# A change to a kernel

A Trainium2 kernel in raw Bass. Each change is traced through the code before it is run; then its result is given, and at the end why.

## The inputs

From the reference program:

~~~python
D_MODEL = 1024
BATCH = 1
SEQ = 128
DEPTH = 2
DEC_BATCH = 1
DEC_SEQ = 512
PAST_LEN = 128
GRID_W = 64
N_HEADS = 8
QK_NOPE = 64
QK_ROPE = 32
V_DIM = 64
Q_RANK = 384
KV_RANK = 256
ROPE_BASE = 10000.0
Q_BLOCK = 128
HY_WIDTH = 512
HY_ORDER = 2
HY_BANDS = 16
HY_EMB = 1 + 2 * HY_BANDS
HY_HIDDEN = 64
SHORT_K = 3
P_HEADS = 8
N_KEYS = 128
N_EXPERTS = N_KEYS * N_KEYS
KEY_DIM = 256
KEY_HALF = KEY_DIM // 2
P_TOPK = 16
TOK_BLOCK = 128
IN_COLS = Q_RANK + KV_RANK + QK_ROPE + (HY_ORDER + 1) * HY_WIDTH + 2 * D_MODEL
EPS = 1e-6
kernel_name = 'hybrid_mla_hyena_peer_diffusion_step'
_drawn_inputs = setup_inputs
def setup_inputs(seed: int = 0) -> dict:
    key = jax.random.key(seed)
    ks = iter(jax.random.split(key, 40))
    def nrm(shape, s):
        return jax.random.normal(next(ks), shape, jnp.float32) * s
    D = D_MODEL
    return {
        'x_prompt': nrm((BATCH, SEQ, D), 1.0),
        'x_sample': nrm((DEC_BATCH, DEC_SEQ, D), 1.0),
        'cache_ckv': nrm((DEC_BATCH, DEPTH, PAST_LEN, KV_RANK), 1.0),
        'cache_krope': nrm((DEC_BATCH, DEPTH, PAST_LEN, QK_ROPE), 1.0),
        'c': nrm((DEC_BATCH, D), 1.0),
        'c_ctx': nrm((D,), 1.0),
        'w_ada': nrm((DEPTH, D, 6 * D), 0.5 * D ** -0.5),
        'b_ada': nrm((DEPTH, 6 * D), 0.01),
        'norm_mix': 1.0 + nrm((DEPTH, D), 0.02),
        'norm_ffn': 1.0 + nrm((DEPTH, D), 0.02),
        'w_in': nrm((DEPTH, D, IN_COLS), D ** -0.5),
        'q_norm': 1.0 + nrm((DEPTH, Q_RANK), 0.02),
        'kv_norm': 1.0 + nrm((DEPTH, KV_RANK), 0.02),
        'w_uq': nrm((DEPTH, Q_RANK, N_HEADS * (QK_NOPE + QK_ROPE)), Q_RANK ** -0.5),
        'w_ukv': nrm((DEPTH, KV_RANK, N_HEADS * (QK_NOPE + V_DIM)), KV_RANK ** -0.5),
        'w_oa': nrm((DEPTH, N_HEADS * V_DIM, D), (N_HEADS * V_DIM) ** -0.5),
        'w_ob': nrm((DEPTH, HY_WIDTH, D), HY_WIDTH ** -0.5),
        'w_out': nrm((DEPTH, D, D), D ** -0.5),
        'hy_conv_w': nrm((DEPTH, SHORT_K, (HY_ORDER + 1) * HY_WIDTH), SHORT_K ** -0.5),
        'hy_conv_b': nrm((DEPTH, (HY_ORDER + 1) * HY_WIDTH), 0.01),
        'hy_w1': nrm((DEPTH, HY_EMB, HY_HIDDEN), HY_EMB ** -0.5),
        'hy_b1': nrm((DEPTH, HY_HIDDEN), 0.1),
        'hy_w2': nrm((DEPTH, HY_HIDDEN, HY_HIDDEN), HY_HIDDEN ** -0.5),
        'hy_b2': nrm((DEPTH, HY_HIDDEN), 0.1),
        'hy_w3': nrm((DEPTH, HY_HIDDEN, HY_ORDER * 2 * HY_WIDTH), 0.1 * HY_HIDDEN ** -0.5),
        'hy_decay': jax.random.uniform(next(ks), (DEPTH, HY_ORDER, 2, HY_WIDTH), jnp.float32, 1.0, 10.0),
        'hy_bias': nrm((DEPTH, HY_ORDER, HY_WIDTH), 0.1),
        'peer_wq': nrm((DEPTH, D, P_HEADS * KEY_DIM), D ** -0.5),
        'peer_keys': nrm((DEPTH, P_HEADS, 2, N_KEYS, KEY_HALF), KEY_HALF ** -0.5),
        'peer_u': nrm((DEPTH, N_EXPERTS, D), D ** -0.5),
        'peer_v': nrm((DEPTH, N_EXPERTS, D), P_HEADS ** -0.5),
        'final_norm': 1.0 + nrm((D,), 0.02),
    }
def setup_inputs(seed=0):
    import zlib
    import numpy as np
    out = dict(_drawn_inputs(seed))
    spreads = {}
    factors = {'cache_ckv': 5.988,
     'cache_krope': 8.0,
     'b_ada': 3.922,
     'norm_mix': 2.967,
     'norm_ffn': 4.453,
     'q_norm': 8.0,
     'kv_norm': 2.831,
     'hy_conv_b': 6.536,
     'final_norm': 2.899}
    for name, (base, spread) in spreads.items():
        noise = np.random.default_rng([zlib.crc32(name.encode()), seed]).standard_normal(out[name].shape)
        drawn = base * np.exp(spread * noise) if base else spread * noise
        out[name] = __import__('jax').numpy.asarray(drawn.astype(out[name].dtype))
    for name, factor in factors.items():
        out[name] = (out[name] * factor).astype(out[name].dtype)
    return out
~~~

## The kernel

This version passes the check below. Parts that the changes do not touch are left out, as marked.

~~~python
import math
from contextlib import ExitStack
from itertools import chain, islice
import concourse.bass as bass
import numpy as np
from concourse import mybir
D, KD = 1024, 8
DEPTH, SEQ, DEC_SEQ, PAST, GRID_W = 2, 128, 512, 128, 64
NH, NOPE, ROPE, VD, QR, KVR = 8, 64, 32, 64, 384, 256
HQ = NOPE + ROPE
HYW, HID, EMB, BANDS = 512, 64, 33, 16
PH, NK, TOPK = 8, 128, 16
NHP = 2 * PH
# ... lines 14 to 17 left out
TILES = (SEQ + DEC_SEQ) // 128
# ... lines 19 to 51 left out
class Group:
    def __init__(self, name):
        self.name, self.latent = name, name == "s"
        self.t0, self.nt, self.nk, self.gi = (1, 4, 5, 1) if self.latent else (0, 1, 1, 0)
# ... lines 56 to 63 left out
        if self.latent:
            self.o = dict(xn=0, cqraw=0, kvraw=1536, cqn=2688, ckvn=4224, qT=0, KT=4096, V=9216, prob=11776, probT=13056,
                          attn=14336, cqnT=9216, ckvT=11776, q_tm=13056, rope=14592,
# ... lines 67 to 69 left out
        else:
            self.o = dict(xn=0, cqraw=1024, kvraw=1408, cqn=1696, ckvn=2080, qT=3744, KT=4768, V=5792, prob=6304, probT=6560,
                          attn=6816, cqnT=2336, ckvT=2720, q_tm=2976, rope=0,
# ... lines 73 to 76 left out
    def lo(self, i):
        return i % 4 if self.latent else 2 + i % 3
# ... lines 79 to 88 left out
    def out_bank(self, q):
        return q % 8 if self.latent else 2 + q % 6
    def totals(self):
        nt, nk, kp, N = self.nt, self.nk, len(self.k_pieces), self.nt * NH
        nc = 3 + self.ckv_banks + self.kr_banks
        return dict(
            ss1=nt, xn=nt, tr1=8, hT1=8, qkv_ps=2 * nt, qkv_raw=2 * nt, ss_qkv=2 * nt, cn=nt, trc=nc, cT=nc, q_ps=nt, q_tm=nt,
            q_rope=nt if self.latent else 0, trq=2 * nt, qT=2 * nt, k_ps=kp, kT=kp, v_ps=nk, v=nk, s_ps=N, smax=N, prob=N,
            trp=N, pT=N, o_ps=N, attn=nt, tra=nt, aT=nt, hyc_ps=12, hyc_mid=12, hyc=12, tru=2 * nt, u=2 * nt,
            **({} if self.latent else dict(f_ps=2, f_red=2, f=2, h_ps=4, win=4, wh=4, sd=2, K_ps=4, K=4, bias0=2)),
            U_ps=2 * self.ny, ub=4 if self.latent else 0, uo=4 if self.latent else 0, Ym=4 if self.latent else 2, Yc=2 * self.ny,
            y_ps=8, y=8, mg_ps=32 - 3 * EARLY * self.latent, **{n: EARLY * self.latent for n in ("ea_th", "ea", "eb_ps", "eb_th")},
            ea_ps=2 * EARLY * self.latent, th=16 - 2 * EARLY * self.latent, mm=8, mg=8, dgr=4, row_ps=8, row=8, out_ps=4 * nt, r2=4 * nt, xadd=4 * nt,
            ss2=nt, h2=nt, tr2=8, hT2=8, **{n: NHP * len(self.parts) for n in ("qh_ps", "qh", "sc_ps", "sc")}, ctx=32 if self.latent else 0,
            state=0 if self.latent else 32)
    def pace(self):
        nt, k = self.nt, self.T / 512
        at = [20 * k] + [10] * nt + [15] + [8] * nt + [8, 10] + [4.5] * (NH * nt) + [10] + [8 * k + 2] * (6 if self.latent else 12)
# ... lines 107 to 113 left out
DENSE = [(layer, g) for layer in range(DEPTH) for g in GR]
ADA_FIRST = 9
ADA_PIECES = DEPTH * 24
def starts():
    out, at = [], {n: 0 for n in GR[0].totals()}
# ... lines 119 to 123 left out
START = starts()
def weight_loads():
    out = []
    for d, (layer, g) in enumerate(DENSE):
        nt = g.nt
        if d == 0:
            out += [((d, "ada", i), 2048, None, ("ada_ps", i + 1)) for i in range(ADA_FIRST)]
        at = START[d]
        def free(n, v, at=at):
            return n, at[n] + v
        out += [((d, "qc"), KD * QR, None, free("qkv_ps", 2 * nt)), ((d, "kvc"), KD * (KVR + ROPE), None, free("qkv_ps", 2 * nt)),
                ((d, "uq"), 3 * 768, None, free("q_ps", nt)), ((d, "ukv"), 2048, None, free("v_ps", nk_of(g)))]
# ... lines 136 to 148 left out
        else:
            out += hy + [((d, "dft"), 512, "hT", free("y_ps", 8))]
            out += [load for i in range(4) for load in gates[i]]
        out += [((d, "out", i), 2048, g.o["out3"] if g.latent and i == 3 else None, free("out_ps", 4 * (nt - 1) + i + 1)) for i in range(4)]
        out += [((d, "keys"), 2048, g.o["keys"], free("sc_ps", NHP * len(g.parts)))]
# ... lines 154 to 159 left out
    placed, held, at = {}, [], 0
# ... lines 161 to 177 left out
def by_vector(layer, m):
    beside_queries = FIRST_QUERY * TOKEN <= m < (FIRST_QUERY + NHP) * TOKEN
    beside_prompt = layer < DEPTH - 1 and PROMPT_FROM * TOKEN <= m < PROMPT_TO * TOKEN
    return 1 if (beside_queries or beside_prompt) and m % TOKEN == TOKEN - 1 else 0
def expert_slots():
    used, pe_n, dve_n, out, before, last = [0] * NB, 0, 0, {}, {}, {}
# ... lines 184 to 188 left out
    for layer in range(DEPTH):
        for n in range(SLOTS):
# ... lines 191 to 193 left out
            out["p", layer, n] = (n % QUAD, layer * QUADS + n // QUAD + 1, "acc", dve_n)
        for m in range(STEPS_S):
            own = HALF - by_vector(layer, m)
            for i in range(HALF):
# ... lines 198 to 201 left out
                out["s", layer, m * HALF + i] = (b, used[b], "v_pe", pe_n) if i < own else (b, used[b], "acc", dve_n)
# ... lines 203 to 206 left out
def spread(pace, first, steps, end):
    order, done, at, whole = [], 0, 0.0, sum(pace[first:]) * end
    for k, us in enumerate(pace):
        order.append("D")
# ... lines 211 to 216 left out
PIECES = 8
INLINE = {4: 0}
FILTER_PASSES = 2 * DEPTH
# ... lines 220 to 225 stand in the diff
    for k in range(len(GR[0].pace())):
        first.append("P")
        upto = min(more, -(-more * (k + 1) // MODULATION_BESIDE))
# ... lines 229 to 233 left out
    for layer in range(DEPTH):
        pace = GR[1].pace()
        wq = len(pace) - 2 * (NHP + 1)
# ... lines 237 to 241 left out
        at = [k for k, name in enumerate(order) if name == "D"]
        assert "E" not in order[at[wq + 4]:]
        order = order[:at[wq + 4] + 1]
        order += ["G"] + ["D"] * 4 + ["V", "R1"] + ["D"] * 4 + ["V", "V", "R1"] + ["D"] * 4 + ["V", "V", "R1", "D"]
        more = layer + 1 < DEPTH
        second, between = NHP, [f"R{j}" for j in (2, 3, 4) for _ in range(PIECES)]
        points, given, first, last = (len(GR[0].pace()) if more else 0), 0, TOKENS + 11, TOKENS_S - 10
        for m in range(5, TOKENS_S + 1):
            order.append("V")
            if second:
                order.append("D")
                second -= 1
            elif between and (more or m < TOKENS or m % 3 == 0):
# ... lines 255 to 269 left out
def dense_first(order):
    out, at, point = [], 0, -1
    for name in order:
        point += name == "P"
        if name == "D" and at or name == "P" and at and point not in BEHIND:
            out.insert(at, name)
            at += 1
        elif name == "V":
            at = len(out)
            out.append(name)
        else:
            out.append(name)
    return out
GROUP_SEMS = list(GR[0].totals())
SHARED_SEMS = """ada_ps arow mod chain lvec lrow lfil lada0 lada1 lada2 x_in ldec0 ldec1 lw3 lkeys arrived top ge gw gw1 top1 ge1 px
 F_in F_w3 F_decay F_ps F_red F_f F_h F_win F_wh F_bias F_sd F_K F_Ko F_Kd spill0 spill1 rest
 load0 load1 load2 load3 load4 load5 v_pe ttr p_small inner th_p sq th_e gated w_ready diag acc acc_read x_done fsq y_done""".split()
def build(nc, I, O):
    f32, u32, i32 = mybir.dt.float32, mybir.dt.uint32, mybir.dt.int32
    ALU, ACT, AX = mybir.AluOpType, mybir.ActivationFunctionType, mybir.AxisListType
    ctx = ExitStack()
    with ctx:
        def sb(name, words, dt=f32, parts=128):
            return ctx.enter_context(nc.sbuf_tensor("sb_" + name, [parts, words], dt))
        xflat = sb("x", TILES * D)
        x = xflat[:, :].rearrange("p (t d) -> p t d", d=D)
        hT = sb("hT", KD * 512)
        g2 = sb("g2", 2 * D)[:, :].rearrange("p (g d) -> p g d", g=2)
        ring = sb("ring", RING)
        gbufs = sb("gbufs", 4 * 2 * D)
        keep = sb("keep", 4096)
        h2p = sb("h2p", D)
        arena = sb("arena", ARENA)
        dgeflat = sb("dge", NB * 128)
        eacc = sb("eacc", D)[:, :]
        idx, idx_v = sb("idx", TILES * SLOTS, u32), sb("idx_v", SLOTS, u32)
        gwt = sb("gwt", TILES * SLOTS)
        ident, ones = sb("ident", 128), sb("ones", 128)
        cfm, cth = sb("cfm", 16), sb("cth", 16)
        mods = [sb(f"mod{i}", 96)[:, :].rearrange("p (c g) -> p c g", g=2) for i in range(DEPTH)]
        folds = [sb(f"fold{i}", 48)[:, :].rearrange("p (v c g) -> p v c g", v=3, g=2) for i in range(DEPTH)]
        lvec = sb("lvec", DEPTH * 64)[:, :].rearrange("p (l w) -> p l w", l=DEPTH)
# ... lines 312 to 315 left out
        negt = sb("negt", TILES)
# ... lines 317 to 320 left out
        st = sb("st", 64)
# ... lines 322 to 324 left out
        ps = ctx.enter_context(nc.psum_tensor("ps", [128, 8, 512], f32))
# ... lines 326 to 329 left out
        Z = {n: sem(n) for n in SHARED_SEMS}
        gath = [sem(f"gath{b}") for b in range(NB)]
        gath_u, gath_v = ([sem(f"gath_{half}{b}") for b in range(QUAD)] for half in "uv")
        S = {n: sem("g_" + n) for n in GROUP_SEMS}
        load_sem = [Z[f"load{i}"] for i in range(LOAD_SEMS)]
        def counted(d):
            def at(name, v):
                return S[name], START[d][name] + v
# ... lines 338 to 424 left out
        dge = dgeflat[:, :].rearrange("p (n m) -> p n m", m=128)
# ... lines 426 to 474 left out
        def _(sp):
# ... lines 476 to 503 left out
            for n, (key, words, fixed, _) in enumerate(LOADS):
# ... lines 505 to 509 left out
                if kind == "qc" and not g.latent:
                    if layer:
                        sp.wait_ge(S["dgr"], START[d - 1]["dgr"] + 4)
# ... lines 513 to 519 left out
                if d == 0 and kind == "ukv":
                    sp.dma_start(x[:, 1:TILES, :], I["x"][SEQ:SEQ + DEC_SEQ].rearrange("(t p) d -> p t d", p=128)).then_inc(Z["x_in"], 16)
                if kind == "uq" and g.latent:
                    sp.wait_ge(Z["arrived"], 4 * (layer + 1))
                    v = views["s"]
                    sp.dma_start(v.ckvn[:, 0, :], I["cache_ckv"][layer]).then_inc(S["ctx"], 16)
                    sp.dma_start(krp[:, 0, NOPE:HQ], I["cache_kr"][layer]).then_inc(S["ctx"], 16)
# ... lines 527 to 547 left out
                if kind == "uq" and not g.latent:
                    v = views["p"]
                    sp.wait_ge(*at("cn", 1))
                    sp.dma_start(O["ckv"][layer], v.ckvn[:, 0, :]).then_inc(S["state"], 16)
                    sp.dma_start(O["kr"][layer], krp[:, 0, NOPE:HQ]).then_inc(S["state"], 16)
# ... lines 553 to 560 left out
            sp.wait_ge(S["qh_ps"], START[-1]["qh_ps"] + 2 * NHP)
            sp.dma_start(hT[:, 0:D], I["final_norm"].partition_broadcast(128)).then_inc(final, 16)
            for t in range(TILES):
                sp.wait_ge(Z["y_done"], t + 1)
                sp.dma_start(O["y"][t * 128:t * 128 + 128, :], x[:, t, :]).then_inc(final, 16)
            sp.wait_ge(final, 16 * (TILES + 1))
        @block.tensor
        def _(pe):
# ... lines 569 to 609 left out
            def dense(d):
                layer, g = DENSE[d]
                s, v, at, nt, T = S, views[g.name], counted(d), g.nt, g.T
                if d == 0:
                    pe.wait_ge(Z["rest"], 16 * 5)
                pe.wait_ge(*at("xn", nt))
# ... lines 616 to 622 stand in the diff
                pe.wait_ge(*loaded((d, "kvc")))
                wq, wkv = weights((d, "qc"), QR), weights((d, "kvc"), KVR + ROPE)
                pe.wait_ge(*at("hT1", KD))
                for j in range(nt):
                    for i, (w, cn) in enumerate(((wq, QR), (wkv, KVR + ROPE))):
                        b = g.lo(2 * j + i)
                        claim(b, *at("ss_qkv", 2 * j + i + 1))
                        for k in range(KD):
                            m = pe.matmul(ps[:, b, 0:cn], v.hT[:, k, j * 128:j * 128 + 128], w[:, k, :], start=(k == 0), stop=(k == 7))
                        m.then_inc(s["qkv_ps"], 1)
                    yield
                for c in range(3):
                    claim(g.hi(c), *at("cT", c + 1))
                for j in range(nt):
                    pe.wait_ge(*at("cn", j + 1))
                    for c in range(3):
                        m = pe.transpose(ps[:, g.hi(c), j * 128:j * 128 + 128], v.cqn[:, j, c * 128:c * 128 + 128], ident[:, :])
                        if j == nt - 1:
                            m.then_inc(s["trc"], 1)
# ... lines 642 to 644 left out
                for q in range(g.ckv_banks):
                    claim(g.hi(n), *at("cT", n + 1))
                    for r in range(4 * q, min(4 * q + 4, 2 * g.nk)):
                        m = pe.transpose(ps[:, g.hi(n), (r % 4) * 128:(r % 4) * 128 + 128],
                                         v.ckvn[:, r % g.nk, (r // g.nk) * 128:(r // g.nk) * 128 + 128], ident[:, :])
                    m.then_inc(s["trc"], 1)
                    n += 1
                for q in range(g.kr_banks):
                    claim(g.hi(n), *at("cT", n + 1))
                    for r in range(4 * q, min(4 * q + 4, g.nk)):
                        m = pe.transpose(ps[0:HQ, g.hi(n), (r % 4) * 128:(r % 4) * 128 + 128], krp[:, r, :], ident[:, :])
                    m.then_inc(s["trc"], 1)
# ... lines 657 to 660 left out
                pe.wait_ge(*at("cT", 3))
                def q_proj(j):
                    for i in (0, 1):
                        b = g.lo(2 * (j % 2) + i)
                        claim(b, *at("q_tm", j + 1))
# ... lines 666 to 668 left out
                    m.then_inc(s["q_ps"], 1)
                def q_turn(j):
                    pe.wait_ge(*at("q_rope" if g.latent else "q_tm", j + 1))
                    for i in (0, 1):
                        b = g.hi(2 * j + i)
                        claim(b, *at("qT", 2 * j + i + 1))
                        for h in range(4):
                            m = pe.transpose(ps[0:HQ, b, h * 128:h * 128 + 128],
                                             v.q_tm[:, j % 2, (4 * i + h) * HQ:(4 * i + h + 1) * HQ], ident[:, :])
# ... lines 678 to 687 left out
                pe.wait_ge(*at("cT", 3 + g.ckv_banks))
# ... lines 689 to 709 left out
                pe.wait_ge(*at("cT", 3 + g.ckv_banks + g.kr_banks))
# ... lines 711 to 713 left out
                for i in range(N + 2):
                    if i < N:
                        j, h, b = i // NH, i % NH, g.score_bank(i)
                        claim(b, *at("prob", i + 1))
                        for c0 in range(0, g.TK, 512):
                            cn = min(512, g.TK - c0)
# ... lines 720 to 756 left out
                def short_convolution(blocks):
                    for i in blocks:
                        pe.wait_ge(*loaded((d, "hy", i)))
                        w = weights((d, "hy", i), 256)
                        for c in (0, 1):
# ... lines 762 to 767 left out
                            if c and i < 2 and not g.latent:
# ... lines 769 to 774 left out
                                pe.matmul(ps[0:HID, g.lo(i), 0:T], fw, src, start=True, stop=True).then_inc(s["f_ps"], 1)
# ... lines 776 to 988 left out
            def expert_step(group, layer):
# ... lines 990 to 996 left out
                for m in range(STEPS_S):
                    t, h = 1 + m // HALVES, m % HALVES
                    if h == 0 and t > 1:
                        pe.wait_ge(Z["acc_read"], layer * (TILES - 1) + t - 1)
                    own = HALF - by_vector(layer, m)
                    for i in range(own):
                        b, _, _, count = SLOT["s", layer, m * HALF + i]
                        pe.wait_ge(Z["diag"], count)
                        for c in (0, 1):
                            q = pe.matmul(ps[:, c, :], dge[:, b, :], gbuf[b][:, D + c * 512:D + c * 512 + 512],
                                          start=(h == 0 and i == 0), stop=(h == HALVES - 1 and i == own - 1), skip_group_check=True)
                        q.then_inc(Z["v_pe"], 1)
# ... lines 1009 to 1018 left out
        def _(act):
            act.wait_ge(setup, 16 * 2)
            act.activation(cth[:, :], cfm[:, :], ACT.Tanh, scale=0.5).then_inc(silu, 1)
            def modulation():
                for i in range(ADA_PIECES + 1):
                    b = ada_bank(i)
                    act.wait_ge(Z["ada_ps"], i + 1)
                    if i < ADA_PIECES:
                        m = act.activation(arow[:, i % 2, :], ps[:, b, 0:256], ACT.Copy)
                    if i:
                        layer, c0 = (i - 1) // 24, (i - 1) % 24 * 2
# ... lines 1030 to 1047 stand in the diff
                    act.activation(v.hT[:, c, 0:T], ps[:, g.lo(c), 0:T], ACT.Identity, scale=fold[:, 0, c, g.gi:g.gi + 1],
                                   bias=mod[:, c, g.gi:g.gi + 1]).then_inc(s["hT1"], 1)
                yield
                for j in range(nt):
                    for i, (dst, w, sq) in enumerate(((v.cqraw, QR, QR), (v.kvraw, KVR + ROPE, KVR))):
                        n = 2 * j + i
                        act.wait_ge(*at("qkv_ps", n + 1))
                        act.activation(dst[:, j, 0:w], ps[:, g.lo(n), 0:w], ACT.Copy).then_inc(s["qkv_raw"], 1)
                        if n:
                            act.wait_ge(*at("ss_qkv", n))
                        act.activation(v.cqn[:, j, 0:sq], ps[:, g.lo(n), 0:sq], ACT.Square, accum_out=st[:, 8 + 2 * j + i:9 + 2 * j + i]).then_inc(s["ss_qkv"], 1)
                    yield
                n = 0
                for c in range(3):
                    act.wait_ge(*at("trc", n + 1))
                    act.activation(v.cqnT[:, c, 0:T], ps[:, g.hi(n), 0:T], ACT.Copy).then_inc(s["cT"], 1)
                    n += 1
                for q in range(g.ckv_banks):
                    w = (min(4 * q + 4, 2 * g.nk) - 4 * q) * 128
                    act.wait_ge(*at("trc", n + 1))
                    act.activation(v.ckvT[:, q * 512:q * 512 + w], ps[:, g.hi(n), 0:w], ACT.Copy).then_inc(s["cT"], 1)
                    n += 1
                for q in range(g.kr_banks):
                    w = (min(4 * q + 4, g.nk) - 4 * q) * 128
                    act.wait_ge(*at("trc", n + 1))
                    src = ps[NOPE:HQ, g.hi(n):g.hi(n) + 1, 0:w].to_broadcast([ROPE, NH, w])
                    act.activation(v.KT[NOPE:HQ, :, q * 512:q * 512 + w], src, ACT.Copy).then_inc(s["cT"], 1)
# ... lines 1075 to 1081 left out
                for j in range(nt):
                    act.wait_ge(*at("q_ps", j + 1))
                    if j >= 2:
                        act.wait_ge(*at("trq", 2 * (j - 1)))
                    b = g.lo(2 * (j % 2))
                    act.activation(v.q_tm[:, j % 2, :].rearrange("p (v c) -> p v c", v=2), ps[:, b:b + 2, 0:QR], ACT.Copy,
                                   scale=HQ ** -0.5).then_inc(s["q_tm"], 1)
# ... lines 1089 to 1094 left out
                for i, (h0, nh, kt, n_kt) in enumerate(g.k_pieces):
                    act.wait_ge(*at("k_ps", i + 1))
                    w = nh * n_kt * 128
                    act.activation(v.KT[0:NOPE, h0:h0 + nh, kt * 128:(kt + n_kt) * 128],
                                   ps[0:NOPE, g.lo(i), 0:w].rearrange("p (h t) -> p h t", h=nh), ACT.Copy).then_inc(s["kT"], 1)
# ... lines 1100 to 1109 left out
                for i in range(nt * NH):
# ... lines 1111 to 1114 left out
                    act.activation(v.prob[:, i % 2, 0:g.TK], psf[:, b * 512:b * 512 + g.TK], ACT.Exp, bias=nmax[:, i % 4:i % 4 + 1],
                                   accum_out=ssum[:, i:i + 1]).then_inc(s["prob"], 1)
# ... lines 1117 to 1120 left out
                for j in range(nt):
                    act.wait_ge(*at("tra", j + 1))
                    act.activation(v.attnT[:, :, j * 128:j * 128 + 128], ps[:, g.lo(j), :].rearrange("p (c t) -> p c t", c=4), ACT.Copy).then_inc(s["aT"], 1)
# ... lines 1124 to 1147 left out
                for o in (0, 1):
# ... lines 1149 to 1158 left out
                    for j in range(nt):
                        act.wait_ge(*at("tru", o * nt + j + 1))
                        act.activation(v.u_tm[:, j, :], ps[:, g.lo(j), :], ACT.Copy).then_inc(s["u"], 1)
# ... lines 1162 to 1189 left out
                for c in range(KD):
                    for cp, q in products_at(g, c):
# ... lines 1192 to 1196 left out
                        elif cp >= 2:
# ... lines 1198 to 1205 left out
                for q in range(4 * nt):
                    if q % 4 == 3:
# ... lines 1208 to 1211 left out
                        act.activation(v.junk2, x[:, g.t0 + j, :], ACT.Square, accum_out=st[:, j:j + 1]).then_inc(s["ss2"], 1)
                    yield
                for c in range(KD):
                    act.wait_ge(*at("tr2", c + 1))
                    act.activation(v.hT[:, c, 0:T], ps[:, g.lo(c), 0:T], ACT.Copy).then_inc(s["hT2"], 1)
                yield
                for p, (j0, j1) in enumerate(g.parts):
                    w = (j1 - j0) * 128
                    for i in range(NHP + 1):
                        n = NHP * p + i
                        if i < NHP:
                            act.wait_ge(*at("qh_ps", n + 1))
                            if n >= 4:
                                act.wait_ge(*at("sc_ps", n - 3))
# ... lines 1226 to 1231 stand in the diff
                    if f % 2 == 0:
                        for i, dst in enumerate((Filters.f1T, Filters.f2T)):
                            act.wait_ge(Z["F_red"], f + i + 1)
# ... lines 1235 to 1255 left out
            def expert_step(group, layer):
                if group == "p":
                    for m in range(QUADS):
# ... lines 1259 to 1261 left out
                        act.wait_ge(Z["inner"], layer * QUADS + m + 1)
                        act.activation(dth[:, q:q + QUAD], din[:, q:q + QUAD], ACT.Tanh, scale=GELU_C).then_inc(Z["th_p"], 1)
# ... lines 1264 to 1269 left out
                def weights_of_step(m, q):
                    act.wait_ge(Z["ttr"], dots_before + HALF * (m + 1))
                    act.activation(dcube[:, q:q + 2], dots[:, q:q + 2], ACT.Square, scale=GELU_A ** 0.5 / GELU_C).then_inc(Z["sq"], 1)
                    act.wait_ge(Z["sq"], k0 + m + 1)
                    for i in (q, q + 1):
                        act.activation(dth[:, i:i + 1], dots[:, i:i + 1], ACT.Tanh, scale=dcube[:, i:i + 1], bias=dots[:, i:i + 1]).then_inc(Z["th_e"], 1)
                    act.wait_ge(Z["gated"], k0 + m + 1)
                    act.wait_ge(Z["th_e"], HALF * (k0 + m + 1))
                    for i in (q, q + 1):
# ... lines 1279 to 1285 stand in the diff
                for m in range(STEPS_S):
                    t, h = 1 + m // HALVES, m % HALVES
                    q = (m % GROUPS) * HALF
                    weights_of_step(m, q)
                    for i in range(HALF - by_vector(layer, m)):
                        if m >= GROUPS:
# ... lines 1292 to 1297 stand in the diff
                        squares(t - 1)
                    if m % TOKEN == TOKEN - 1:
                        yield
                if layer == DEPTH - 1:
                    squares(TILES - 1)
# ... lines 1303 to 1322 left out
        def _(dve):
# ... lines 1324 to 1328 left out
            def rsqrt(cols, n, to=32):
                u, y, t = st[:, cols:cols + n], st[:, to:to + n], st[:, 48:48 + n]
                link(dve.tensor_scalar(t.bitcast(i32), u.bitcast(i32), 1, None, ALU.logical_shift_right))
                link(dve.tensor_scalar(y.bitcast(i32), t.bitcast(i32), -1.0, 1597463007.0, ALU.mult, ALU.add))
                link(dve.tensor_scalar(u, u, -0.5, None, ALU.mult))
                for _ in range(3):
                    link(dve.tensor_tensor(t, y, y, ALU.mult))
                    link(dve.tensor_tensor(t, t, u, ALU.mult))
                    link(dve.scalar_tensor_tensor(out=y, in0=t, scalar=1.5, in1=y, op0=ALU.add, op1=ALU.mult))
            def mean(cols, n, width):
                link(dve.tensor_scalar(st[:, cols:cols + n], st[:, cols:cols + n], 1.0 / width, EPS, ALU.mult, ALU.add))
# ... lines 1340 to 1378 left out
            def spectra():
                for f in range(FILTER_PASSES):
                    layer, o = f // 2, f % 2
                    if o == 0:
                        for i in (0, 1):
# ... lines 1384 to 1386 left out
                            elif f:
# ... lines 1388 to 1401 left out
                    for n in range(4):
                        kc, r = n // 2, n % 2
                        dve.wait_ge(Z["F_Ko"], 4 * f + n + 1)
                        even, odd = ps[:, 0, :], Filters.K4[kc][:, 2 + r, :]
                        dve.tensor_tensor(Filters.K4[kc][:, r, :], even, odd, ALU.add)
# ... lines 1407 to 1421 stand in the diff
                k0 = g.nk - nt
                for j in range(nt):
                    yield
                    dve.wait_ge(*at("ss_qkv", 2 * j + 2))
                    mean(8 + 2 * j, 1, QR)
                    mean(9 + 2 * j, 1, KVR)
                    rsqrt(8 + 2 * j, 2, 32 + 2 * j)
                    dve.scalar_tensor_tensor(out=v.cqn[:, j, :], in0=v.cqraw[:, j, :], scalar=st[:, 32 + 2 * j:33 + 2 * j], in1=qn_row[:, :],
                                             op0=ALU.mult, op1=ALU.mult)
                    dve.scalar_tensor_tensor(out=v.ckvn[:, k0 + j, :], in0=v.kvraw[:, j, 0:KVR], scalar=st[:, 33 + 2 * j:34 + 2 * j],
# ... lines 1432 to 1434 left out
                    if g.latent:
# ... lines 1436 to 1440 left out
                        dve.tensor_tensor(dst, ta, tb, ALU.add).then_inc(s["cn"], 1)
                    else:
                        dve.tensor_copy(dst, kr).then_inc(s["cn"], 1)
                yield
                for j in range(nt):
                    if g.latent:
                        dve.wait_ge(*at("q_tm", j + 1))
                        dve.wait_ge(*(at("q_rope", j) if j else at("cn", nt)))
                        qv = v.q_tm[:, j % 2, :].rearrange("p (h c) -> p h c", c=HQ)
# ... lines 1450 to 1477 left out
                def sine_argument(i):
# ... lines 1479 to 1481 left out
                    reduced(v.ftmp[0:HID], ps[0:HID, g.lo(i), 0:T], fb[:, i:i + 1]).then_inc(s["f_red"], 1)
                def windowed(o, part):
                    for i in part:
# ... lines 1485 to 1489 left out
                        dve.tensor_tensor(v.wh[:, i % g.wb, :], ps[:, g.lo(i), :], v.win[:, i % 2, :], ALU.mult).then_inc(s["wh"], 1)
# ... lines 1491 to 1605 left out
                def second_norm(j):
                    dve.wait_ge(*at("ss2", j + 1))
                    mean(j, 1, D)
                    rsqrt(j, 1, 32 + j)
                    link(dve.scalar_tensor_tensor(out=v.xn2, in0=x[:, g.t0 + j, :], scalar=st[:, 32 + j:33 + j], in1=v.rows[:, 1, :],
# ... lines 1611 to 1628 left out
                def best_sixteen(p, i):
                    j0, j1 = g.parts[p]
                    tiles, n = range(j0, j1), NHP * p + i + 1
# ... lines 1632 to 1646 left out
                        m = dve.max_index(i16[j].bitcast(u32)[:, i, 8:16], s16[j][:, i, 8:16], scr[:, j, :])
                    link(m)
                for p in range(len(g.parts)):
# ... lines 1650 to 1655 stand in the diff
            def candidates(s16, i16, mem, heads):
                cand, cidx, i16f = mem["cand"], mem["cidx"], mem["i16f"]
                link(dve.tensor_copy(i16f, i16.bitcast(u32)))
# ... lines 1659 to 1751 left out
            def dot(group, layer, n, q, h2):
                b, used, _, _ = SLOT[group, layer, n]
                dve.wait_ge((gath_u if group == "p" else gath)[b], 16 * used)
                dve.tensor_tensor_reduce(gbuf[b][:, 0:D], gbuf[b][:, 0:D], h2, GELU_C if group == "s" else 1.0, 0.0, ALU.mult, ALU.add,
                                         dots[:, q:q + 1]).then_inc(Z["ttr"], 1)
                dotted[0] += 1
            def gelu_argument(q, n, gates):
                dv, cube, inn, dg = (t[:, q:q + n] for t in (dots, dcube, din, dgate))
                dve.wait_ge(Z["ttr"], dotted[0])
                dve.scalar_tensor_tensor(out=cube, in0=dv, scalar=GELU_A, in1=dv, op0=ALU.mult, op1=ALU.mult).then_inc(Z["p_small"], 1)
                smalls[0] += 1
                dve.wait_ge(Z["p_small"], smalls[0])
                dve.scalar_tensor_tensor(out=inn, in0=cube, scalar=1.0, in1=dv, op0=ALU.add, op1=ALU.mult).then_inc(Z["inner"], 1)
                dve.tensor_tensor(dg, dv, gates, ALU.mult).then_inc(Z["p_small"], 1)
                smalls[0] += 1
            def add_value(group, layer, n, q, first):
# ... lines 1768 to 1770 left out
                if added[0]:
                    dve.wait_ge(Z["acc"], added[0])
                if first:
                    m = dve.tensor_scalar(eacc, gbuf[b][:, D:2 * D], dw[:, q:q + 1], None, ALU.mult)
                else:
                    m = dve.scalar_tensor_tensor(out=eacc, in0=gbuf[b][:, D:2 * D], scalar=dw[:, q:q + 1], in1=eacc, op0=ALU.mult, op1=ALU.add)
                m.then_inc(Z["acc"], 1)
                added[0] += 1
            def expert_step(group, layer):
                if group == "p":
                    smalls_of = {}
                    def finish_quad(m):
                        q = QUAD * (m % 2)
                        dve.wait_ge(Z["th_p"], layer * QUADS + m + 1)
                        dve.wait_ge(Z["p_small"], smalls_of[m])
# ... lines 1786 to 1806 left out
                    dve.wait_ge(Z["acc"], added[0])
                    link(dve.tensor_tensor(eacc, eacc, g2[:, 0, :], ALU.mult))
                    m = dve.tensor_tensor(x[:, 0, :], x[:, 0, :], eacc, ALU.add)
                    m.then_inc(Z["x_done"] if layer == DEPTH - 1 else Z["px"], 1)
# ... lines 1811 to 1813 left out
                def add_experts(t):
                    dve.wait_ge(Z["v_pe"], SLOT["s", layer, of_tile(layer, t, "v_pe")[-1]][3])
                    total = ps[:, 0:2, :].rearrange("p b n -> p (b n)")
                    if of_tile(layer, t, "acc"):
                        dve.wait_ge(Z["acc"], added[0])
                        dve.tensor_tensor(eacc, total, eacc, ALU.add).then_inc(Z["acc_read"], 1)
                        dve.wait_ge(Z["acc_read"], layer * (TILES - 1) + t)
                        link(dve.tensor_tensor(eacc, eacc, g2[:, 1, :], ALU.mult))
                    else:
# ... lines 1823 to 1830 stand in the diff
                    mean(t, 1, D)
                    rsqrt(t, 1, 32 + t)
                    dve.scalar_tensor_tensor(out=x[:, t, :], in0=x[:, t, :], scalar=st[:, 32 + t:33 + t], in1=hT[:, 0:D],
                                             op0=ALU.mult, op1=ALU.mult).then_inc(Z["y_done"], 1)
                def add_kept(m):
                    own, q = HALF - by_vector(layer, m), (m % GROUPS) * HALF
                    if own < HALF:
                        dve.wait_ge(Z["w_ready"], HALF * (k0 + m + 1))
                    for i in range(own, HALF):
                        add_value("s", layer, m * HALF + i, q + i, m * HALF + i == of_tile(layer, 1 + m // HALVES, "acc")[0])
                for m in range(STEPS_S):
# ... lines 1842 to 1845 left out
                    dve.wait_ge(Z["ttr"], dotted[0])
                    dve.tensor_tensor(dgate[:, q:q + HALF], dots[:, q:q + HALF], gwt[:, t * SLOTS + h * HALF:t * SLOTS + h * HALF + HALF],
                                      ALU.mult).then_inc(Z["gated"], 1)
# ... lines 1849 to 1852 left out
                    if layer == DEPTH - 1 and t > 1 and h == 3:
# ... lines 1854 to 1859 left out
                add_experts(TILES - 1)
                if layer == DEPTH - 1:
                    finish_tile(TILES - 1)
# ... lines 1863 to 1868 left out
            dve.tensor_reduce(sel[:, :], ident[:, :].rearrange("p (j m) -> p m j", j=4)[:, 0:2, :], AX.X, ALU.add).then_inc(silu, 1)
# ... lines 1870 to 1873 left out
        def _(pool):
            def dense(d):
                layer, g = DENSE[d]
                s, v, at, nt, T = S, views[g.name], counted(d), g.nt, g.T
# ... lines 1878 to 1970 left out
            def gather_half(layer, n, value):
# ... lines 1972 to 1976 left out
                elif before is not None and value:
                    pool.wait_ge(Z["acc"], SLOT[before][3])
                elif before is not None:
                    pool.wait_ge(Z["ttr"], layer * (STEPS_S * HALF + SLOTS) + n - QUAD + 1)
# ... lines 1981 to 1983 left out
            def gather(layer, n):
# ... lines 1985 to 1989 left out
                if n == 4:
                    pool.wait_ge(S["h2"], START[2 * layer + 1]["h2"] + 4)
# ... lines 1992 to 2025 left out
            def ada_load(n):
                if n >= 3:
                    pool.wait_ge(Z["ada_ps"], ADA_FIRST + n - 2)
                for part, dst in enumerate(ada_halves[n % 3]):
                    pool.dma_start(dst, I["w_ada"][(ADA_FIRST + n) // 24, (ADA_FIRST + n) % 24, :, part * D:part * D + D]).then_inc(Z[f"lada{n % 3}"], 16)
# ... lines 2031 to 2108 left out
    I = {k[3:]: nc.dram_tensor(k, a.shape, mybir.dt.from_np(a.dtype), kind="ExternalInput").ap()
         for k, a in arr.items()}
# ... lines 2111 to 2117 left out
~~~

## The check

Each version is built for the chip and then run in the instruction-level simulator with its race detector on. The run must end, and the outputs must be finite and agree with the reference within bounds. A version can fail by a data race, a semaphore race, a deadlock, NaN or inf, wrong values, a read of memory that it has not written, or a refusal by the build. The simulator fills memory that was never written with NaN and refuses most reads of bytes that still belong to an earlier tile.

## Change 1, to the kernel above

~~~diff
--- before.py
+++ after.py
@@ -220,6 +220,7 @@
 MODULATION_BESIDE = 53
 FILTER_POINTS = 3 * DEPTH + 9 * FILTER_PASSES
 PAIR_HEADS = 2
+SQUARES, SQUARES_AT = 2560, NHP - 6
 MERGED_BY_VECTOR = 7
 def phases():
     first, done, more = ["P"] * ADA_FIRST, 0, ADA_PIECES + 1 - ADA_FIRST
@@ -616,7 +617,11 @@
                 for c in range(KD):
                     claim(g.lo(c), *at("hT1", c + 1))
                     for j in range(nt):
-                        m = pe.transpose(ps[:, g.lo(c), j * 128:j * 128 + 128], v.xn[:, j, c * 128:c * 128 + 128], ident[:, :])
+                        to = ps[:, g.lo(c), j * 128:j * 128 + 128]
+                        if g.latent:
+                            m = pe.matmul(to, x[:, g.t0 + j, c * 128:c * 128 + 128], dge[:, j, :], start=True, stop=True)
+                        else:
+                            m = pe.transpose(to, v.xn[:, j, c * 128:c * 128 + 128], ident[:, :])
                     m.then_inc(s["tr1"], 1)
                 yield
                 pe.wait_ge(*loaded((d, "qc")))
@@ -1030,18 +1035,24 @@
                         m = act.activation(mods[layer][:, c0:c0 + 2, :], ps[:, b, 256:260].rearrange("p (c g) -> p c g", g=2), ACT.Copy)
                     m.then_inc(Z["arow"], 1)
                     yield
+            def square_of_row(layer, t):
+                if layer:
+                    act.wait_ge(Z["x_done"], t)
+                    if t > 1:
+                        act.wait_ge(S["ss1"], START[2 * layer + 1]["ss1"] + t - 1)
+                act.activation(hT[:, SQUARES:SQUARES + D], x[:, t, :], ACT.Square, accum_out=st[:, 3 + t:4 + t]).then_inc(S["ss1"], 1)
             def dense(d):
                 layer, g = DENSE[d]
                 s, v, at, nt, T = S, views[g.name], counted(d), g.nt, g.T
                 mod, fold = mods[layer], folds[layer]
                 if d == 0:
                     act.wait_ge(Z["rest"], 16 * 5)
-                if d == 1:
-                    act.wait_ge(Z["x_in"], 16)
                 if not g.latent and layer:
                     act.wait_ge(Z["px"], layer)
-                for j in range(nt):
-                    act.activation(v.xn[:, j, :], x[:, g.t0 + j, :], ACT.Square, accum_out=st[:, j:j + 1]).then_inc(s["ss1"], 1)
+                if not g.latent:
+                    act.activation(v.xn[:, 0, :], x[:, 0, :], ACT.Square, accum_out=st[:, 0:1]).then_inc(s["ss1"], 1)
+                elif layer:
+                    square_of_row(layer, nt)
                 act.wait_ge(Z["mod"], 9 if layer else 2)
                 for c in range(KD):
                     act.wait_ge(*at("tr1", c + 1))
@@ -1226,6 +1237,12 @@
                             act.activation(v.qh[:, i % 4, 0:w], ps[:, 4 + i % 2, 0:w], ACT.Copy).then_inc(s["qh"], 1)
                         if g.latent and p == 0 and i - 1 in INLINE:
                             pair_weights(layer, INLINE[i - 1])
+                        if d == 0 and SQUARES_AT <= i < SQUARES_AT + TILES - 1:
+                            if i == SQUARES_AT:
+                                act.wait_ge(Z["x_in"], 16)
+                            else:
+                                act.wait_ge(S["ss1"], START[1]["ss1"] + i - SQUARES_AT)
+                            square_of_row(0, i - SQUARES_AT + 1)
                         yield
             def spectra():
                 for f in range(FILTER_PASSES):
@@ -1279,7 +1296,7 @@
                         act.activation(dw[:, i:i + 1], dth[:, i:i + 1], ACT.Identity, scale=dgate[:, i:i + 1], bias=dgate[:, i:i + 1]).then_inc(Z["w_ready"], 1)
                     act.wait_ge(Z["w_ready"], HALF * (k0 + m + 1))
                 def squares(t):
-                    act.wait_ge(Z["x_done"], t + 1)
+                    act.wait_ge(Z["x_done"], TILES - 1 + t + 1)
                     if t:
                         act.wait_ge(Z["fsq"], t)
                     act.activation(hT[:, D:2 * D], x[:, t, :], ACT.Square, accum_out=st[:, t:t + 1]).then_inc(Z["fsq"], 1)
@@ -1292,6 +1309,8 @@
                             kept = min(i, HALF - by_vector(layer, m - GROUPS) - 1)
                             act.wait_ge(Z["v_pe"], SLOT["s", layer, (m - GROUPS) * HALF + kept][3])
                         act.activation(dge[:, q + i, :], ident[:, :], ACT.Copy, scale=dw[:, q + i:q + i + 1]).then_inc(Z["diag"], 1)
+                    if t > 1 and h == 2 and layer < DEPTH - 1:
+                        square_of_row(layer + 1, t - 1)
                     if layer == DEPTH - 1 and t > 1 and h == 2:
                         if t == 2:
                             squares(0)
@@ -1407,15 +1426,24 @@
                         first, second = (even, odd) if r == 0 else (odd, even)
                         dve.tensor_tensor(odd, first, second, ALU.subtract).then_inc(Z["F_Kd"], 1)
                         yield
+            def roots_of_rows():
+                mean(4, TILES - 1, D)
+                rsqrt(4, TILES - 1, 36)
             def dense(d):
                 layer, g = DENSE[d]
                 s, v, at, nt, T = S, views[g.name], counted(d), g.nt, g.T
                 mod, fold = mods[layer], folds[layer]
-                dve.wait_ge(*at("ss1", nt))
-                mean(0, nt, D)
-                rsqrt(0, nt)
-                for j in range(nt):
-                    dve.tensor_scalar(v.xn[:, j, :], x[:, g.t0 + j, :], st[:, 32 + j:33 + j], None, ALU.mult).then_inc(s["xn"], 1)
+                if g.latent:
+                    if layer:
+                        dve.wait_ge(*at("ss1", nt))
+                        roots_of_rows()
+                    for j in range(nt):
+                        dve.tensor_scalar(dge[:, j, :], ident[:, :], st[:, 36 + j:37 + j], None, ALU.mult).then_inc(s["xn"], 1)
+                else:
+                    dve.wait_ge(*at("ss1", nt))
+                    mean(0, 1, D)
+                    rsqrt(0, 1)
+                    dve.tensor_scalar(v.xn[:, 0, :], x[:, 0, :], st[:, 32:33], None, ALU.mult).then_inc(s["xn"], 1)
                 yield
                 dve.wait_ge(Z["lrow"], 48 * (layer + 1))
                 dve.wait_ge(Z["rest"], 16 * 5)
@@ -1650,6 +1678,9 @@
                     for i in range(NHP + 1):
                         if i >= 1:
                             best_sixteen(p, i - 1)
+                        if d == 0 and i == NHP:
+                            dve.wait_ge(S["ss1"], START[1]["ss1"] + TILES - 1)
+                            roots_of_rows()
                         if g.latent and p == 0 and i in INLINE:
                             route_heads(layer, INLINE[i])
                         yield
@@ -1823,8 +1854,7 @@
                         dve.tensor_tensor(eacc, total, g2[:, 1, :], ALU.mult).then_inc(Z["acc_read"], 1)
                         dve.wait_ge(Z["acc_read"], layer * (TILES - 1) + t)
                     m = dve.tensor_tensor(x[:, t, :], x[:, t, :], eacc, ALU.add)
-                    if layer == DEPTH - 1:
-                        m.then_inc(Z["x_done"], 1)
+                    m.then_inc(Z["x_done"], 1)
                 def finish_tile(t):
                     dve.wait_ge(final, 16)
                     dve.wait_ge(Z["fsq"], t + 1)
~~~

### Trace

1. The diff in order:
 - Constants: `SQUARES = 2560`, `SQUARES_AT = NHP - 6 = 10`.
 - PE: latent transposes become `matmul(x tile, dge[:, j, :])` into the banks `g.lo(c)`.
 - ACT: new `square_of_row` writes `hT[:, 2560:3584]` and `st[:, 3+t]`, and increments `S["ss1"]`. Latent `dense` keeps only row 4 of layer 1.
 - ACT queries of d=0: rows 1 to 4 are squared at i=10..13.
 - ACT `squares`: the `x_done` threshold rises by `TILES - 1`.
 - ACT expert steps: `square_of_row(layer + 1, t - 1)` at h=2 for t=2..4.
 - DVE: `roots_of_rows` over st 4..7 to 36..39. Latent dense writes diagonals into `dge`. The roots for d=1 are taken at the end of d=0.
 - DVE `add_experts`: increments `x_done` in both layers.

2. New matmul. Stationary is x [128 tokens, 128 columns], moving is the diagonal [128,128]. The Trainium skill gives `lhsT.T @ rhs`, so the output is [column, token], each token scaled by its root: the transpose of the normed tile. Both operands are f32, the output is 128 f32 columns of one bank, and `start=True, stop=True` stands on each. The four groups of a bank use disjoint columns, and none accumulates later, so a cleared bit does no harm. Legal and correct in value.

3. Does PE read x before it lands in d=1? ACT waits `x_in` 16 at i=10, and its squares raise `ss1`. DVE waits `START[1]["ss1"] + 4`, then writes the diagonals with `xn`. PE waits `at("xn", nt)`. The chain closes through ACT and DVE.

4. Is `dge` free at d=3? Diagonals of layer 0 are read by PE under `v_pe`. DVE `add_experts(4)` waits the last `v_pe` of tile 4 before `dense(3)`, and its x write comes before `x_done` 4, which ACT's last square awaits. In layer 0 the prompt experts use "acc", which reads `dw` and not `dge`. ACT's next `diag` writes come behind the latent transposes of the same layer, which ACT awaits through `tr1`. That closes.

5. Columns. Row squares use 4..7, and the roots go to 36..39. `rsqrt(8 + 2*j, 2, 32 + 2*j)` reaches 36..39 for latent j=2,3, but only after the diagonals of that dense, behind DVE's wait for `ss_qkv`; the Square outputs at 8..15 are disjoint. Prompt dense uses 0, 8, 9 and 32, 33. Temporaries 48..51 fit. No clash shows.

6. `x_done`. Layer 0 gives t=1..4, so the count is 4. Layer 1 prompt gives 5, then tiles 6..9. `squares(t)` waits 5+t: squares(0) waits 5, squares(4) waits 9. `square_of_row(1, t)` waits t. SP uses `y_done`. The arithmetic agrees.

7. `hT[:, 2560:3584]`. Which other view uses it during d=0 or the layer 0 expert steps is in lines left out (`ada_halves`, the prompt `v.hT`). Nothing is concluded from it.

8. `ss1` counts. Totals are `ss1=nt`: d=0 gives 1, d=1 gives 4, d=2 gives 1, d=3 gives 4. With running sums, START is 0, 1, 5, 6. For d=0, ACT's prompt square makes 1. Rows at i=10..13 make 2..5; the waits `START[1]["ss1"] + i - 10` are 2, 3, 4 and match. DVE waits 5. Good.

9. Layer 1 differs: the rows of d=3 are squared during layer 0's expert steps, and the prompt dense d=2 is placed in those same steps. Which comes first on ACT? `square_of_row(1, 1)` runs at t=2, h=2, step m = HALVES + 2. HALF is 2 from `for i in (q, q + 1)` and SLOTS is 8*16=128, so HALVES=64 and m=66.

10. In `phases`, prompt points are given with `first = TOKENS + 11`, `last = TOKENS_S - 10`. TOKENS stands in a line left out, so its size must be inferred. Sixteen "D" go with V 5..20, and R2's eight pieces with 21..28. Tile 2's experts need R2, so a tile spans more than 28 V; at two steps per V it is 32. `m < TOKENS` paces routing hard until that point, consistent with TOKENS as one tile's tokens, 32. The 24 routing pieces end near V 44, next to `first` = 43. `dense_first` moves a "P" only to before the nearest V.

11. So ACT's order is: step 66 lies in V 33, `square_of_row(1, 1)`, then prompt `dense(2)` near V 43. A tile of 16 tokens with TOKENS 16 gives V 16 against 27: the same order.

12. Values: `ss1` is 5 after d=1. `square_of_row(1, 1)` waits `x_done` 1 and, as t=1, has no `ss1` wait; it makes 6. The prompt square of d=2 would make 7. DVE's `dense(2)` runs `dve.wait_ge(*at("ss1", nt))`, which is START[2]+1 = 6. Row 1's increment has already met it.

13. Does anything else order DVE behind the prompt square? After the wait, DVE does `mean(0, 1, D)` on `st[:, 0:1]`, then `rsqrt`, then writes `v.xn[:, 0, :]`. ACT's `act.activation(v.xn[:, 0, :], x[:, 0, :], ACT.Square, accum_out=st[:, 0:1])` writes both. Handshakes of V 43 precede both; the printed ones do not include this square's completion. ACT waits `px`, an older DVE event. DVE may read st 0 before, during or after the accumulator write, and both engines write `xn` unordered.

14. Later rows: `square_of_row(1, 2)` at m=130, V 65, waits START[3]+1 = 7. The prompt square came near V 43, so the count is 7 and ACT goes on; row 2 makes 8. `square_of_row(1, 3)` waits 8, row 4 waits 9, and the final count is 10, which is START[3]+4. No deadlock, since each of these waits is met; only the order of the increments is swapped.

15. Is it a semaphore race instead? Both increments come from ACT, whose queue is strict FIFO by the Trainium skill, so value 6 always belongs to row 1. The wait is met by a definite but wrong increment; what lacks order is the memory under it.

16. Ranking: the swapped `ss1` order in layer 1 leaves DVE's read of `st[:, 0:1]` and write of prompt `xn` unordered against ACT's square. It holds on every schedule if the prompt dense begins after V 33, as `TOKENS + 11` indicates. Remaining doubt is the hidden TOKENS and the hidden hT map. Forecast: a data race.

Verdict before the run: it fails with a data race (chance of passing: 17 in 100).

### Result

The version failed with a data race.

~~~text
RaceCondition: Single-core race (core 0)
WRITE(sb_st) without proper synchronization with prior op READ(sb_st) which is DVE instruction #2483, but this WRITE is only synchronized with DVE instructions through #2474.
Prior Instruction I-23312 : DVE TensorTensor wait:S[k_chain]>=583 out=[dt.float32@sb_st_set+48:[[64, 128], [1, 1]]] in=[dt.float32@sb_st_set+48:[[64, 128], [1, 1]], dt.float32@sb_st_set:[[64, 128], [1, 1]]] op=AluOpType.mult  update:S[k_chain]++1
Current Instruction I-12540 : ACT Activation wait:S[k_px]>=1 out=[dt.float32@sb_arena_set:[[16384, 128], [1, 1024]], dt.float32@sb_st_set:[[64, 128], [1, 1]]] in=[dt.float32@sb_x_set:[[5120, 128], [1, 1024]], 0, 1, 0] func=ActivationFunctionType.Square  update:S[k_g_ss1]++1
~~~

## Trying a fix

Steps 9 to 13 found it. The current instruction I-12540 is ACT's layer 1 prompt Square, waiting `k_px` 1 and writing st 0; the prior I-23312 is DVE's multiply in `rsqrt(0, 1)`, reading st 0. Step 12's wait for 6 must become 7, row 1 plus prompt.

~~~diff
--- before.py
+++ after.py
@@ -1441,5 +1441,5 @@
                         dve.tensor_scalar(dge[:, j, :], ident[:, :], st[:, 36 + j:37 + j], None, ALU.mult).then_inc(s["xn"], 1)
                 else:
-                    dve.wait_ge(*at("ss1", nt))
+                    dve.wait_ge(*at("ss1", nt + layer))
                     mean(0, 1, D)
                     rsqrt(0, 1)
~~~

DVE waits 1 in layer 0 and 7 in layer 1, so the prompt square is counted. Row 2 already waits 7 before it makes 8, and rows 3 and 4 end at 10, as `dense(3)` expects. ACT reached the prompt square in the run, so row 2, whose wait needs 7, stands behind it. No count or space is added. The remaining risk is a clash hidden behind this one, most likely in `hT[:, SQUARES:SQUARES + D]` or an early use of `dge`. Chance of passing: 74 in 100.

The patched version passed the check.

The run confirms that a wait for 7 in layer 1 orders DVE behind the prompt square. It tests only this placement, and the version was not run on a chip. The patch cures the fault and gives up no overlap. "must become 7" is too strong: a separate counter for the rows would also do. The 7 holds only while row 1's square precedes the prompt square and row 2's follows it.

## Why change 1 failed

The code supplies the rule: a threshold on a shared counter names an event only if the increments occur in the assumed order. Before the change every `ss1` increment stood inside `dense`, so they came in the order of `DENSE`. A chip could be harmed: nothing makes DVE wait for the accumulator output, so it may scale the prompt by a stale sum, and both engines write `v.xn` unordered.

The trace in hindsight. The forecast was right. Steps 12 and 13 decided it: the first found the wait that row 1 meets, the second the memory left unordered. The counts in steps 6, 8 and 14 hold.

Step 8 assumed running sums for the unprinted body of `starts()`. Steps 10 and 11 inferred TOKENS; the failing run bears out that row 1's square comes before the prompt square. Step 7 left the map of `hT` open, and the patched version, which keeps `SQUARES`, settles it for the simulator. The unordered writes of `xn` in step 13 have the same cause, and the patched version orders them too.

To carry over. When an increment of a counter shared by several phases moves to another place in the schedule, recount every wait on that counter, since an increment out of its assumed order can meet another phase's threshold while the final total still agrees.
